# A change to a kernel

A Trainium2 kernel in Tile for eight cores. Each change is traced through the code before it is run; then its result is given, and at the end why.

## The inputs

From the reference program:

~~~python
D_MODEL = 1024
BATCH = 1
SEQ = 512
DEPTH = 2
N_META = 16
BLOCK = 128
WINDOW = 128
ATT_HEADS = 8
ATT_KV_HEADS = 2
HEAD_DIM = 64
SSM_HEADS = 16
SSM_HEAD_DIM = 64
SSM_INNER = SSM_HEADS * SSM_HEAD_DIM
SSM_GROUPS = 2
SSM_STATE = 64
SSM_CONV = 4
CONF_DIM = D_MODEL
CONF_KERNEL = 31
D_FF = 4 * D_MODEL
EPS = 1e-6
LN_EPS = 1e-5
Q_W = ATT_HEADS * HEAD_DIM
KV_W = ATT_KV_HEADS * HEAD_DIM
BC_W = SSM_GROUPS * SSM_STATE
XBC_W = SSM_INNER + 2 * BC_W
S_Q = Q_W
S_K = S_Q + KV_W
S_V = S_K + KV_W
S_Z = S_V + SSM_INNER
S_XBC = S_Z + XBC_W
IN_W = S_XBC + SSM_HEADS
MIX_W = Q_W + SSM_INNER
N_EVEN = (DEPTH + 1) // 2
N_ODD = DEPTH // 2
FRONT_PAD = BLOCK - N_META
kernel_name = "hybrid_swa_ssd_conformer_trunk"
~~~

The reference program's inputs, by name, type and shape, before any split over the cores:

~~~text
x: bfloat16 [1, 512, 1024]
meta_tokens: bfloat16 [16, 1024]
mix_norm_even: bfloat16 [1, 1024]
w_in: bfloat16 [1, 1024, 3088]
ssm_conv_w: bfloat16 [1, 4, 1280]
ssm_conv_b: bfloat16 [1, 1280]
dt_bias: bfloat16 [1, 16]
a_log: bfloat16 [1, 16]
d_skip: bfloat16 [1, 16]
ssm_norm_w: bfloat16 [1, 1024]
q_norm: bfloat16 [1, 64]
k_norm: bfloat16 [1, 64]
sinks: bfloat16 [1, 8]
w_out: bfloat16 [1, 1536, 1024]
mix_norm_odd: bfloat16 [1, 1024]
pw1_w: bfloat16 [1, 1024, 2048]
pw1_b: bfloat16 [1, 2048]
dw_w: bfloat16 [1, 31, 1024]
dw_b: bfloat16 [1, 1024]
ln_g: bfloat16 [1, 1024]
ln_b: bfloat16 [1, 1024]
pw2_w: bfloat16 [1, 1024, 1024]
pw2_b: bfloat16 [1, 1024]
mlp_norm: bfloat16 [2, 1024]
w_up: bfloat16 [2, 1024, 4096]
w_down: bfloat16 [2, 4096, 1024]
~~~

## The kernel

This version passes the check below. Parts that the changes do not touch are left out, as marked.

~~~python
import numpy as np
import ml_dtypes
import concourse.bass as bass
from concourse import mybir
BF = mybir.dt.bfloat16
F32 = mybir.dt.float32
AF = mybir.ActivationFunctionType
OP = mybir.AluOpType
AX = mybir.AxisListType
EPS = 1e-6
LN_EPS = 1e-5
NEG = -1e30
# ... lines 13 to 33 left out
C_ID, C_TRI, C_SEL, C_DIST = 0, 128, 256, 512
# ... lines 35 to 66 left out
R_CWX, R_CWB, R_CBX, R_CBB, R_SN, R_QK, R_GO, R_GM = 0, 4, 8, 9, 10, 11, 12, 13
R_BA, R_BG, R_DWB, R_LNG, R_LNB, R_P2B, R_DW = 15, 16, 17, 18, 19, 20, 21
# ... lines 69 to 71 left out
def kernel(tc, ins, outs):
    nc = tc.nc
    out = outs[0]
    V, S, T, P, D = nc.vector, nc.scalar, nc.tensor, nc.gpsimd, nc.sync
# ... lines 76 to 84 left out
    with ExitStack() as es:
        W = es.enter_context(tc.sbuf_pool(name="wts", bufs=1))
        K = es.enter_context(tc.sbuf_pool(name="keep", bufs=1))
        X = es.enter_context(tc.sbuf_pool(name="tmp", bufs=2))
        RX = es.enter_context(tc.sbuf_pool(name="rx", bufs=3))
        PM = es.enter_context(tc.psum_pool(name="pm", bufs=3))
        PY = es.enter_context(tc.psum_pool(name="py", bufs=1))
        PA = es.enter_context(tc.psum_pool(name="pa", bufs=2))
        PS = es.enter_context(tc.psum_pool(name="ps", bufs=2))
        def dbg(name, ap, shape, dt):
            if DBG:
                t = nc.dram_tensor("dbg_" + name, list(shape), dt)
                nc.sync.dma_start(out=t[tuple(slice(None) for _ in shape)], in_=ap)
# ... lines 98 to 104 stand in the diff
        S.dma_start(out=xt[64:80, :], in_=ins["meta_tokens"][:, :])
        ct = W.tile([128, C_END], BF, name="ct")
        S.dma_start(out=ct[:, 0:256], in_=ctab[:, 0:256])
        gT = K.tile([128, 8], BF, name="gT")
        S.dma_start(out=gT[:], in_=ins["mix_norm_even"][0].rearrange("(k p) -> p k", p=128))
        dw_in = K.tile([31, 128], BF, name="dw_in")
        S.dma_start(out=dw_in[:], in_=ins["dw_w"][0])
        ident = ct[:, C_ID:C_ID + 128]
        tri = ct[:, C_TRI:C_TRI + 128]
# ... lines 114 to 120 left out
        sel2 = W.tile([16, 2, 128], F32, name="sel2")
# ... lines 122 to 127 left out
        S.add_instruction(mybir.InstLoadActFuncSet(act_func_set_id=6, name=nc.get_next_instruction_name(), engine=S.engine))
        def power(o, i, scale, p, bias=None):
# ... lines 130 to 133 left out
        def warm(n, behind=None, cols=512):
            wps = PA.tile([128, 512], F32, name="at", tag="at")
# ... lines 136 to 140 left out
        def beat(f):
            def g(*a, **k):
                m = f(*a, **k)
                beats.append(m)
                return m
            return g
# ... lines 147 to 151 left out
        win = W.tile([128, 8, 578], BF, name="win", tag="win")
# ... lines 153 to 157 left out
        def load_win(idx, gate=None):
            for o, src, w in [offs[i] for i in idx]:
                d = D.dma_start(out=win[:, :, o:o + w], in_=wi[:, :, bass.ds(src, w)])
                if gate is not None:
# ... lines 162 to 168 stand in the diff
        V.tensor_scalar(ssx[:, 2:3], ssx[:, 1:2], 1.0 / 1024, EPS, OP.mult, OP.add)
        power(ssx[:, 3:4], ssx[:, 0:1], 1.0 / 1024, -0.5, bias=ssx[:, 2:3])
        dgx = K.tile([80, 2, 80], BF, name="dgx")
        V.tensor_scalar(dgx[:, 0, :], ident[0:80, 0:80], ssx[:, 3:4], None, OP.mult)
        V.scalar_tensor_tensor(dgx[:, 1, :], ident[0:80, 0:80], ssx[:, 3:4], dgx[:, 0, :], OP.mult, OP.subtract)
# ... lines 174 to 178 left out
        uT = [K.tile([128, 8, 272], BF, name="uTA", tag="partA"), K.tile([128, 8, 256], BF, name="uTB", tag="partB")]
# ... lines 180 to 182 left out
        for i in range(2):
            for j in range(2):
                v_up = V.tensor_tensor(fl[i][:, 4 * j:4 * j + 4, :], up[j][:, :, 32 * i:32 * i + 32], gain_k(j, 32), OP.mult)
        for j in range(2):
            V.tensor_tensor(uT[0][:, 4 * j:4 * j + 4, 0:16], up[j][:, :, 64:80], gain_k(j, 16), OP.mult)
        turn = []
# ... lines 189 to 256 left out
        wup = [W.tile([128, 8, 512], BF, name="wup0"), None]
# ... lines 258 to 261 left out
        def load_mlp(L, i):
            for j in range(4):
                L.append(D.dma_start(out=wup[i][:, 2 * j:2 * j + 2, :], in_=ins["w_up"][i, j * 256:j * 256 + 256, :].rearrange("(k p) f -> p k f", p=128)))
            for j in range(4):
                L.append(D.dma_start(out=wdn[i][:, j:j + 1, :], in_=ins["w_down"][i, j * 128:j * 128 + 128, :].rearrange("(m p) f -> p m f", p=128)))
        def late_loads():
# ... lines 268 to 286 left out
        def paced(L, depth, gate=None):
            for i, d in enumerate(L):
                if i >= depth:
                    after(d, L[i - depth], sync=True)
                elif gate is not None:
                    after(d, gate, sync=True)
# ... lines 293 to 299 left out
        pc = K.tile([128, 24], F32, name="pc")
        after(V.tensor_copy(pc[:, 0:15], pp[:, 0:15]), v_up)
        def col(r):
            return pc[:, r:r + 1]
        V.tensor_scalar(pc[0:64, R_QK:R_QK + 1], pc[0:64, R_QK:R_QK + 1], 0.125, None, OP.mult)
        cdx = K.tile([128, 9, 128], BF, name="cdx")
        for i in (4, 5, 6, 7, 0, 1, 2, 3):
            cdx_last = V.tensor_scalar(cdx[:, i, :], ident, col(R_CWX + i), None, OP.mult)
        after(V.tensor_copy(spf[:, 4:5], sp[:, 4:5]), v_up)
# ... lines 309 to 314 stand in the diff
                V.tensor_copy(bias[:, o + 16:o + 17], sp[:, 4:5])
            sk = K.tile([32, 1], F32, name="sk")
            V.tensor_tensor(sk[:], spf[0:32, 4:5], ident[0:32, 16:17], OP.mult)
            V.tensor_scalar(bias[0:32, D_TM:D_TM + 272], bias[0:32, D_TM:D_TM + 272], sk[:], None, OP.add)
        pc2 = K.tile([128, 6], F32, name="pc2")
        dwd = K.tile([128, 31, 128], BF, name="dwd")
        gl = K.tile([128, 30 + 528], BF, name="gl")
        V.memset(gl[:, 0:30], 0.0)
        def conv_taps():
            pw = PS.tile([128, 64], BF, name="pp", tag="sd")
# ... lines 325 to 333 left out
        xraw = K.tile([128, 3 + 528], BF, name="xraw")
        braw = K.tile([128, 3 + 528], BF, name="braw")
# ... lines 336 to 344 left out
        def residual():
            hp = PM.tile([128, 528], BF, name="hp", tag="mm")
            T.transpose(hp[:, 0:16], xm[:], ident[0:16, 0:16])
            for b in range(4):
                T.transpose(hp[:, 16 + b * 128:144 + b * 128], xr[:, b, :], ident)
            for h in H:
                h.h = X.tile([128, h.nt], F32, name=f"h0{h.s}", tag="hx" + h.s)
                S.copy(h.h[:], hp[:, h.t0:h.t0 + h.nt])
        def sigmoid_of(e, o):
            S.activation(o, e, AF.Exp, scale=-1.0)
# ... lines 355 to 367 stand in the diff
            nt, u = h.nt, uT[h.i]
            ps = PM.tile([128, 272], F32, name="mm", tag="mm")
            for k in range(8):
                m = T.matmul(ps[:, 0:nt], lhsT=win[:, k, o:o + 128], rhs=u[:, k, :], start=k == 0, stop=k == 7)
            return ps[:, 0:nt]
        def stage_qk(h):
            nt, u, s = h.nt, uT[h.i], h.s
            nb = len(h.blk)
# ... lines 376 to 385 stand in the diff
            if h.i == 0:
                V.tensor_copy(kM[:, 0:16], kT[:, 0:16])
                h.kT_op = kT_op
        def stage_vdt(h):
            nt, u, s = h.nt, uT[h.i], h.s
            nb = len(h.blk)
            h.dt = K.tile([128, 3, 2], F32, name="dt" + s)
            h.ahl = K.tile([128, 3, 4], BF, name="ahl" + s)
            if h.i == 0:
                V.memset(h.dt[:, 0, :], 0.0)
            pvt = PM.tile([128, 512], F32, name="mm", tag="mm")
            pv = pvt[:, 0:66 * nb].rearrange("p (b f) -> p b f", b=nb)
            for c, (o, L) in enumerate(h.blk):
                for k in range(8):
                    T.matmul(pv[0:L, c, :], lhsT=u[:, k, o:o + L], rhs=win[:, k, 512:578], start=k == 0, stop=k == 7)
            if h.i == 0:
                S.copy(vt[0:16, 0, 0:64], pv[0:16, 0, 0:64])
# ... lines 403 to 413 stand in the diff
            V.tensor_copy(h.ahl[:, 0:nb, 0:2], ad)
            h.dt_op = V.tensor_tensor(h.ahl[:, 0:nb, 2:4], ad, h.ahl[:, 0:nb, 0:2], OP.subtract)
        def stage_bc(h):
# ... lines 417 to 448 stand in the diff
            nm = K.tile([128, 3], BF, name="nm" + s)
            for c, (o, L) in enumerate(h.blk):
                b = h.b0 + c
                q = h.qT[:, o:o + L]
                kc = kT[:, h.t0 + o:h.t0 + o + L]
# ... lines 454 to 460 left out
                sc = PA.tile([128, 512], F32, name="at", tag="at")
                T.matmul(sc[0:L, 0:n], lhsT=ident[0:L, 0:L], rhs=bias[0:L, bo:bo + n], start=True, stop=True)
                f = 0
                for kk, m in pieces:
# ... lines 465 to 470 stand in the diff
            else:
                T.matmul(sm[0:17, 0:nt].rearrange("p (c f) -> p c f", c=2), lhsT=ident[0:17, 0:17],
                         rhs=bias[0:17, D_TM + 144:D_TM + 272].unsqueeze(1).to_broadcast([17, 2, 128]), start=True, stop=True)
            T.matmul(sm[0:17, 0:nt], lhsT=kM[:], rhs=h.qT[:, 0:nt], start=False, stop=True, skip_group_check=True)
# ... lines 475 to 481 left out
            sT = PA.tile([128, 512], F32, name="at", tag="at")
            if h.i == 0:
                T.matmul(sT[:, 0:384], lhsT=ident, rhs=bias[:, D_TC - 128:D_TC + 256], start=True, stop=True)
            else:
                T.matmul(sT[:, 0:512].rearrange("p (c f) -> p c f", c=2), lhsT=ident,
                         rhs=bias[:, D_TC:D_TC + 256].unsqueeze(1).to_broadcast([128, 2, 256]), start=True, stop=True)
            for i, (c, o, p) in enumerate(slots):
# ... lines 489 to 494 stand in the diff
                beat(T.matmul)(sm[0:17, o:o + L], lhsT=nm[0:L, c:c + 1].to_broadcast([L, 17]), rhs=ident[0:L, 0:L],
                         start=False, stop=True, skip_group_check=True)
                if npc:
                    T.matmul(sT[:, f:f + 128 * npc].rearrange("p (c f) -> p c f", c=npc), lhsT=nm[:, c:c + 1].to_broadcast([128, 128]),
                             rhs=ident.unsqueeze(1).to_broadcast([128, npc, 128]), start=False, stop=True, skip_group_check=True)
                    f += 128 * npc
            pT = X.tile([128, 512], BF, name="pT", tag="pT")
# ... lines 502 to 507 stand in the diff
                beat(T.matmul)(ov[:, o:o + 128], lhsT=vt[:, h.b0 + c - p, :], rhs=pT[:, i * 128:i * 128 + 128],
                         start=False, stop=True, skip_group_check=True)
# ... lines 510 to 515 stand in the diff
            ag(s, h.rxa[:], h.att[:, 0:nt])
            dbg("att" + s, h.att[:, 0:nt], [64, nt], BF)
            dbg("q" + s, h.qT[:, 0:nt], [64, nt], BF)
        def stage_decay(h):
# ... lines 520 to 549 stand in the diff
            T.matmul(y[:, 0:nt], lhsT=cdx[:, 8, :], rhs=h.xs[:, 0:nt], start=True, stop=True)
            groups = [[0], [1, 2]] if h.i == 0 else [[0, 1]]
            for g in groups:
                nc_ = len(g)
                L = h.blk[g[0]][1]
                o0 = h.blk[g[0]][0]
# ... lines 556 to 602 stand in the diff
                    if not (h.i == 1 and i == nc_ - 1):
# ... lines 604 to 609 stand in the diff
            S.mul(h.mx[:, 0:nt], yz[:, 0:nt], col(R_SN))
# ... lines 611 to 622 stand in the diff
                    after(m, behind)
                pay = K.tile([1, n], BF, name="py" + nm)
                S.copy(pay[:], ps[0:1, 0:n])
                return pay[:]
            rx = K.tile([8, n], BF, name="ry" + nm)
            return rx, make
        def row_power(rx, n, lhsT, scale, p, tag):
            ps = PA.tile([128, 512], F32, name="at", tag="at")
# ... lines 631 to 634 left out
        def send_h(h, pay, nm, behind=None):
            n = pay.shape[1]
            h.rx = RX.tile([128, 8, n], BF, name="rh" + nm, tag="rx" + h.s)
            h.rq, make = ssq_rows(h.h[:], n, nm, behind)
            ag(h.s, h.rx[:], pay[:], rows=(h.rq[:], make))
        def stage_wout(h):
            nt = h.nt
            pa = PM.tile([128, 272], F32, name="mm", tag="mm")[:, 0:nt]
# ... lines 643 to 649 stand in the diff
                for r in range(4):
                    T.matmul(ps[g], lhsT=wos[:, 4 * g + r, :], rhs=h.rxs[:, 4 * g + r, :], start=r == 0, stop=r == 3)
            h.wout = rb, ps
        def stage_fin(h, nm, gain, behind=None):
            nt = h.nt
            rb, ps = h.wout
            V.tensor_tensor(rb[0][:, 0:nt], rb[0][:, 0:nt], ps[0], OP.mult)
            V.tensor_tensor(h.h[:], h.h[:], rb[0][:, 0:nt], OP.add)
            hg = X.tile([128, 272], F32, name="hg", tag="hg")[:, 0:nt]
            V.tensor_scalar(hg, h.h[:], gain, None, OP.mult)
            V.tensor_tensor(rb[1][:, 0:nt], rb[1][:, 0:nt], ps[1], OP.mult)
            pay = K.tile([128, nt], BF, name="ph" + nm)
            V.scalar_tensor_tensor(pay[:], rb[1][:, 0:nt], gain, hg, OP.mult, OP.add)
            V.tensor_tensor(h.h[:], h.h[:], rb[1][:, 0:nt], OP.add)
            dbg("h1" + h.s, h.h[:], [128, h.nt], F32)
            send_h(h, pay, nm, behind)
# ... lines 666 to 674 stand in the diff
                for k in range(8):
                    mu = T.matmul(ps, lhsT=wup[layer][:, k, m * 128:(m + 1) * 128], rhs=h.rx[:, k, :], start=k == 0, stop=k == 7)
                    h.up_last = mu
                    if k == 0 and m == ms[0] and behind is not None:
                        after(mu, behind)
                rl = X.tile([128, 272], F32, name="rl", tag="rl")
                if m % 2 == 0:
                    S.activation(rl[:, 0:n], ps, AF.Relu)
                    S.activation(a[:, m, 0:n], rl[:, 0:n], AF.Square)
# ... lines 684 to 689 stand in the diff
            for d in range(8):
                ps = psum_mm(d)[:, 0:n]
                for m in range(4):
                    T.matmul(ps, lhsT=wdn[layer][:, m, d * 128:(d + 1) * 128], rhs=a[:, m, 0:n], start=m == 0, stop=m == 3)
                if d % 2 == 0:
# ... lines 695 to 700 stand in the diff
        def stage_res(h, n, nm, gain, nm2):
            red, rbs = h.red, h.rbs
            hg = X.tile([128, 272], F32, name="hg", tag="hg")[:, 0:n]
            S.mul(hg, h.h[:], gain)
            t = X.tile([128, 272], F32, name="t", tag="t")
            ps = psum_mm(0)[:, 0:n]
            for r in range(8):
                h.red_last = T.matmul(ps, lhsT=ident, rhs=red[:, r, :], start=r == 0, stop=r == 7)
            V.tensor_tensor(t[:, 0:n], ps, rbs[:, 0:n], OP.mult)
            pay = K.tile([128, n], BF, name="ph" + nm2)
            h.pay_op = V.scalar_tensor_tensor(pay[:], t[:, 0:n], gain, hg, OP.mult, OP.add)
            hn = X.tile([128, n], F32, name="hm" + nm, tag="hx" + h.s)
            V.tensor_tensor(hn[:], h.h[:], t[:, 0:n], OP.add)
            h.h = hn
            send_h(h, pay, nm2)
        B2 = [(0, 128), (128, 128)]
        def col2(r):
            return pc2[:, r - R_BA:r - R_BA + 1]
        def conf_params():
            pp2 = PS.tile([128, 64], BF, name="pp2", tag="sd")
            T.transpose(pp2[:, 0:6], prm2[:], ident[0:6, 0:6])
            V.tensor_copy(pc2[:, 0:6], pp2[:, 0:6])
# ... lines 723 to 753 stand in the diff
            pay = K.tile([2, 256], F32, name="pl" + h.s)
            rx = K.tile([16, 256], F32, name="rl" + h.s)
# ... lines 756 to 781 stand in the diff
            ag(h.s, h.rxc[:], sv[:], "R p f -> S p R f")
        def stage_conf2(h, nm, gain):
            o = 16 if h.i == 0 else 0
            h0 = h.h[:, o:o + 256]
            hg = X.tile([128, 272], F32, name="hg", tag="hg")[:, 0:256]
            V.tensor_scalar(hg, h0, col2(R_P2B), gain, OP.add, OP.mult)
            ps = PM.tile([128, 272], F32, name="mm", tag="mm")[:, 0:256]
# ... lines 789 to 796 left out
            send_h(h, pay, nm)
        def stage_turn(h):
            hl = K.tile([128, 2, 256], BF, name="hl" + h.s)
            V.tensor_copy(hl[:, 0, :], h.h[:])
            V.tensor_tensor(hl[:, 1, :], h.h[:], hl[:, 0, :], OP.subtract)
# ... lines 802 to 807 stand in the diff
                T.matmul(ps[:, 256 + b:257 + b], lhsT=h.rq[:, b * 128:b * 128 + 128], rhs=ones[0:8, 0:1], start=True, stop=True)
            V.tensor_copy(hT[:], ps[:, 0:256].rearrange("p (b d) -> p b d", b=2))
            power(rc[:], ps[:, 256:258], 1.0 / 1024, -1.0)
        def stage_last(h):
            h.last = []
            reds = RX.tile([128, 2, 8, 128], BF, name="rd" + h.s, tag="rx" + h.s)
            for b in range(2):
                part = K.tile([128, 8, 128], BF, name=f"pt{b}{h.s}", tag=f"pt{b}")
                for c in range(2):
                    ps = psum_mm(2 * b + c)
# ... lines 818 to 826 stand in the diff
                ps = PA.tile([128, 512], F32, name="at", tag="at")
                for r in range(8):
                    h.red_last = T.matmul(ps[:, 0:128], lhsT=ident, rhs=red[:, r, :], start=r == 0, stop=r == 7)
                fo = K.tile([128, 128], BF, name=f"fo{b}{h.s}")
                V.scalar_tensor_tensor(fo[:], ps[:, 0:128], rc[:, b:b + 1], hT[:, b, :], OP.mult, OP.add)
                ro = ros[:, b]
# ... lines 833 to 899 stand in the diff
~~~

## The check

Each version is built for the chip and then run in the instruction-level simulator with its race detector on. The run must end, and the outputs must be finite and agree with the reference within bounds. A version can fail by a data race, a semaphore race, a deadlock, NaN or inf, wrong values, a read of memory that it has not written, or a refusal by the build. The simulator fills memory that was never written with NaN and refuses most reads of bytes that still belong to an earlier tile. Tile gives a tile its slot at its first write; tiles of one tag take their slots in the order in which the code first writes them, while other ready work may be reordered; a deadlock over slots is found when the kernel is built.

## Change 1, to the kernel above

~~~diff
--- before.py
+++ after.py
@@ -98,7 +98,7 @@
         def after(later, earlier, sync=False):
             cls = mybir.DependencyClass.Sync if sync else mybir.DependencyClass.NoSync
             tc.add_manual_dep(later.ins, earlier.ins.name, mybir.DependencyInfo(cls, mybir.DependencyReason.DATA), reason="order")
-        xt = K.tile([80, 1024], BF, name="xt")
+        xt = K.tile([80, 1024], BF, name="xt", tag="EB")
         x2 = ins["x"][0]
         D.dma_start(out=xt[0:32, :], in_=x2[bass.ds(pid_s * 32, 32), :])
         x_load = D.dma_start(out=xt[32:64, :], in_=x2[bass.ds(pid_s * 32 + 256, 32), :])
@@ -162,7 +162,7 @@
                     after(d, gate, sync=True)
             return d
         load_win((4, 5, 6, 7))
-        junk = K.tile([80, 1024], BF, name="junk")
+        junk = K.tile([80, 1024], BF, name="junk", tag="EA")
         ssx = K.tile([80, 4], F32, name="ssx")
         S.activation(junk[:, 0:560], xt[:, 0:560], AF.Square, accum_out=ssx[:, 0:1])
         V.scalar_tensor_tensor(junk[:, 560:], xt[:, 560:], 1.0, xt[:, 560:], OP.mult, OP.mult, accum_out=ssx[:, 1:2])
@@ -309,6 +309,8 @@
         after(V.tensor_tensor(cdx[:, 8, :].rearrange("p (h d) -> p h d", h=2), ident.rearrange("p (h d) -> p h d", h=2),
                               sp[:, 5:7].unsqueeze(2).to_broadcast([128, 2, 64]), OP.mult), v_up)
         bias = K.tile([128, D_END], BF, name="bias")
+        neg = K.tile([128, 128], BF, name="neg")
+        after(V.tensor_scalar(neg[:], tri, 1.0, -NEG, OP.subtract, OP.mult), v_up)
         def make_bias(kT_op):
             after(V.tensor_scalar(bias[:], ct[:, C_DIST:C_END], tb[:, 0:1], None, OP.mult), kT_op)
             for o in (D_M1, D_M2, D_M0):
@@ -355,13 +357,18 @@
             S.activation(o, o, AF.Ln, bias=1.0)
             return S.activation(o, o, AF.Exp, scale=-1.0)
         def silu_from(ps, outs_, n, fbias, nm):
-            c = X.tile([128, 272], F32, name="c" + nm, tag="gg")[:, 0:n]
-            e = X.tile([128, 272], F32, name="e" + nm, tag="th")[:, 0:n]
+            c = X.tile([128, 272], F32, name="c" + nm, tag="sc", bufs=4)[:, 0:n]
+            e = X.tile([128, 272], F32, name="e" + nm, tag="se", bufs=4)[:, 0:n]
             if fbias is None:
                 V.tensor_scalar(c, ps, -43.0, None, OP.max)
             else:
                 V.tensor_scalar(c, ps, fbias, -43.0, OP.add, OP.max)
-            sigmoid_of(c, e)
+            yield
+            S.activation(e, c, AF.Exp, scale=-1.0)
+            yield
+            S.activation(e, e, AF.Ln, bias=1.0)
+            yield
+            S.activation(e, e, AF.Exp, scale=-1.0)
             for o, (p0, p1_) in outs_:
                 V.tensor_tensor(o, c[p0:p1_], e[p0:p1_], OP.mult)
         def proj(h, o):
@@ -376,10 +383,12 @@
             ps = proj(h, 384)
             sq = X.tile([128, 272], BF, name="sq", tag="sq")
             S.activation(sq[:, 0:nt], ps, AF.Square)
+            yield
             ms = PA.tile([128, 512], F32, name="at", tag="at")[:, 0:nt]
             beat(T.matmul)(ms, lhsT=blk64, rhs=sq[:, 0:nt], start=True, stop=True)
             rq = X.tile([128, 272], F32, name="rq", tag="rq")
             power(rq[:, 0:nt], ms, 1.0, -0.5)
+            yield
             h.qT = K.tile([64, 272], BF, name="qT" + s)
             V.scalar_tensor_tensor(h.qT[:, 0:nt], ps[0:64], pc[0:64, R_QK:R_QK + 1], rq[0:64, 0:nt], OP.mult, OP.mult)
             kT_op = V.scalar_tensor_tensor(kT[:, h.t0:h.t0 + nt], ps[64:128], pc[64:128, R_QK:R_QK + 1], rq[64:128, 0:nt], OP.mult, OP.mult)
@@ -403,11 +412,13 @@
                 V.tensor_tensor(h.dt[0:16, 0, :], pv[0:16, 0, 64:66], spf[0:16, 0:2], OP.add)
             S.copy(vt[:, h.b0 + nb - 2:h.b0 + nb, 0:64], pv[:, nb - 2:nb, 0:64])
             V.tensor_tensor(h.dt[:, nb - 2:nb, :], pv[:, nb - 2:nb, 64:66], spf[:, 0:2].unsqueeze(1).to_broadcast([128, 2, 2]), OP.add)
+            yield
             d = h.dt[:, 0:nb, :]
             e1 = X.tile([128, 3, 2], F32, name="e1", tag="e1")[:, 0:nb, :]
             S.activation(e1, d, AF.Abs)
             S.activation(e1, e1, AF.Exp, scale=-1.0)
             S.activation(e1, e1, AF.Ln, bias=1.0)
+            yield
             V.scalar_tensor_tensor(d, d, 0.0, e1, OP.max, OP.add)
             ad = X.tile([128, 3, 2], F32, name="ad", tag="ad")[:, 0:nb, :]
             V.tensor_tensor(ad, d, na[:].unsqueeze(1).to_broadcast([128, nb, 2]), OP.mult)
@@ -417,32 +428,30 @@
             nt, u, s = h.nt, uT[h.i], h.s
             nb = len(h.blk)
             ps = proj(h, 256)
-            h.gate = S.copy(braw[:, 3 + h.t0:3 + h.t0 + nt], ps)
+            S.copy(braw[:, 3 + h.t0:3 + h.t0 + nt], ps)
         def stage_x(h):
             nt, u, s = h.nt, uT[h.i], h.s
             nb = len(h.blk)
             ps = proj(h, 128)
-            V.tensor_copy(xraw[:, 3 + h.t0:3 + h.t0 + nt], ps)
-        def stage_sconv(h):
-            nt, u, s = h.nt, uT[h.i], h.s
-            nb = len(h.blk)
-            h.Bt = K.tile([64, 272], BF, name="Bt" + s)
-            h.Ct = K.tile([64, 272], BF, name="Ct" + s)
-            h.xs = K.tile([128, 272], BF, name="xs" + s)
+            S.copy(xraw[:, 3 + h.t0:3 + h.t0 + nt], ps)
+        def stage_sconv(h, part):
+            nt, s = h.nt, h.s
+            if part == "b":
+                h.Bt = K.tile([64, 272], BF, name="Bt" + s)
+                h.Ct = K.tile([64, 272], BF, name="Ct" + s)
+                outs_, c0, raw, b = [(h.Bt[:, 0:nt], (0, 64)), (h.Ct[:, 0:nt], (64, 128))], 4, braw, R_CBB
+            else:
+                h.xs = K.tile([128, 272], BF, name="xs" + s)
+                outs_, c0, raw, b = [(h.xs[:, 0:nt], (0, 128))], 0, xraw, R_CBX
             ps = PM.tile([128, 272], F32, name="mm", tag="mm")[:, 0:nt]
             for k in range(4):
-                beat(T.matmul)(ps, lhsT=cdx[:, 4 + k, :], rhs=braw[:, h.t0 + k:h.t0 + k + nt], start=k == 0, stop=k == 3)
-            silu_from(ps, [(h.Bt[:, 0:nt], (0, 64)), (h.Ct[:, 0:nt], (64, 128))], nt, col(R_CBB), "b")
-            ps = PM.tile([128, 272], F32, name="mm", tag="mm")[:, 0:nt]
-            for k in range(4):
-                beat(T.matmul)(ps, lhsT=cdx[:, k, :], rhs=xraw[:, h.t0 + k:h.t0 + k + nt], start=k == 0, stop=k == 3)
-            silu_from(ps, [(h.xs[:, 0:nt], (0, 128))], nt, col(R_CBX), "x")
+                T.matmul(ps, lhsT=cdx[:, c0 + k, :], rhs=raw[:, h.t0 + k:h.t0 + k + nt], start=k == 0, stop=k == 3)
+            yield from silu_from(ps, outs_, nt, col(b), part + s)
         def stage_z(h):
-            nt, u, s = h.nt, uT[h.i], h.s
-            nb = len(h.blk)
+            nt, s = h.nt, h.s
             ps = proj(h, 0)
             h.sz = K.tile([128, 272], F32, name="sz" + s)
-            silu_from(ps, [(h.sz[:, 0:nt], (0, 128))], nt, None, "z")
+            yield from silu_from(ps, [(h.sz[:, 0:nt], (0, 128))], nt, None, "z" + s)
         def stage_att(h):
             s, nt = h.s, h.nt
             nb = len(h.blk)
@@ -465,6 +474,7 @@
                     beat(T.matmul)(sc[0:L, f:f + m], lhsT=q, rhs=kk, start=False, stop=True, skip_group_check=True)
                     f += m
                 V.tensor_reduce(nm[0:L, c:c + 1], sc[0:L, 0:n], AX.X, OP.max, negate=True)
+                yield
             sm = PA.tile([128, 512], F32, name="at", tag="at")
             if h.i == 0:
                 T.matmul(sm[0:17, 0:nt], lhsT=ident[0:17, 0:17], rhs=bias[0:17, D_TM:D_TM + 272], start=True, stop=True)
@@ -489,6 +499,7 @@
                 k0 = h.t0 + o - 128 * p
                 beat(T.matmul)(sT[:, i * 128:i * 128 + 128], lhsT=kT[:, k0:k0 + 128], rhs=h.qT[:, o:o + 128],
                          start=False, stop=True, skip_group_check=True)
+            yield
             f = 0
             for c, (o, L) in enumerate(h.blk):
                 npc = min(h.b0 + c, 2)
@@ -502,6 +513,7 @@
             pM = X.tile([32, 272], BF, name="pM", tag="pM")
             S.activation(pM[0:17, 0:nt], sm[0:17, 0:nt], AF.Exp)
             S.activation(pT[:, 0:128 * ns], sT[:, 0:128 * ns], AF.Exp)
+            yield
             ov = PA.tile([128, 512], F32, name="at", tag="at")
             T.matmul(ov[:, 0:nt], lhsT=vt[0:17, 0, :], rhs=pM[0:17, 0:nt], start=True, stop=True)
             for i, (c, o, p) in enumerate(slots):
@@ -510,6 +522,7 @@
             rr = X.tile([64, 272], F32, name="rr", tag="rr")
             S.activation(rr[:, 0:nt], ov[64:128, 0:nt], AF.Ln)
             S.activation(rr[:, 0:nt], rr[:, 0:nt], AF.Exp, scale=-1.0)
+            yield
             h.att = K.tile([64, 272], BF, name="att" + s)
             V.tensor_tensor(h.att[:, 0:nt], ov[0:64, 0:nt], rr[:, 0:nt], OP.mult)
             h.rxa = K.tile([64, 8, h.nt], BF, name="rxa" + s)
@@ -520,30 +533,40 @@
             cum = PS.tile([128, 512], F32, name="sd", tag="sd")
             s = h.s
             h.decay = {}
+            todo = []
             for g in [[0], [1, 2]] if h.i == 0 else [[0, 1]]:
                 nc_ = len(g)
                 L = h.blk[g[0]][1]
                 c0 = g[0]
-                bc = PA.tile([128, 512], F32, name="at", tag="at")[:, 0:nc_ * 2 * L].rearrange("p (c h l) -> p c h l", c=nc_, h=2)
+                if L == 16:
+                    bct = cum[:, 64:96]
+                else:
+                    bct = PA.tile([128, 512], F32, name="at", tag="at")[:, 0:512]
+                bc = bct.rearrange("p (c h l) -> p c h l", c=nc_, h=2)
+                cbp = cum[:, 8 * len(h.decay):]
+                for lo in range(2):
+                    T.matmul(cbp[0:L, 0:2 * nc_].rearrange("p (c h) -> p c h", c=nc_), lhsT=tri[0:L, 0:L],
+                             rhs=h.ahl[0:L, c0:c0 + nc_, 2 * lo:2 * lo + 2], start=lo == 0, stop=lo == 1)
                 for i in range(nc_):
                     for hd in range(2):
                         for lo in range(2):
                             T.matmul(bc[:, i, hd, :], lhsT=h.ahl[0:L, c0 + i, 2 * lo + hd:2 * lo + hd + 1].to_broadcast([L, 128]),
                                      rhs=tri[0:L, 0:L], start=lo == 0, stop=lo == 1)
-                cbp = cum[:, 8 * len(h.decay):]
-                for lo in range(2):
-                    T.matmul(cbp[0:L, 0:2 * nc_].rearrange("p (c h) -> p c h", c=nc_), lhsT=tri[0:L, 0:L],
-                             rhs=h.ahl[0:L, c0:c0 + nc_, 2 * lo:2 * lo + 2], start=lo == 0, stop=lo == 1)
-                nac = X.tile([128, 4], F32, name="nac", tag="nac")
+                nac = X.tile([128, 4], F32, name="nac", tag=f"nac{L}")
                 V.tensor_scalar(nac[0:L, 0:2 * nc_], cbp[0:L, 0:2 * nc_], -1.0, None, OP.mult)
-                E = (K if h.i else X).tile([128, 2, 2, 128], F32, name="E" + s, tag="E" + s)[:, 0:nc_, :, 0:L]
+                E = K.tile([128, nc_, 2, L], F32, name=f"E{L}" + s, tag=("E16" if L == 16 else "EA" if h.i == 0 else "EB"))
+                Ec = K.tile([64, nc_, 2, L], F32, name=f"Ec{L}" + s)
+                h.decay[c0] = (E, Ec)
+                S.activation(Ec, bc[0:64], AF.Exp)
+                todo.append((L, nc_, bc, nac, E))
+            yield
+            for L, nc_, bc, nac, E in todo:
+                for i in range(nc_):
+                    T.matmul(bc[0:L, i], lhsT=ident[0:L, 0:L], rhs=neg[0:L, 0:L].unsqueeze(1).to_broadcast([L, 2, L]),
+                             start=False, stop=True, skip_group_check=True)
                 for i in range(nc_):
                     for hd in range(2):
-                        V.tensor_scalar(E[0:L, i, hd, :], bc[0:L, i, hd, :], nac[0:L, 2 * i + hd:2 * i + hd + 1], 0.0, OP.add, OP.min)
-                S.activation(E[0:L], E[0:L], AF.Exp)
-                Ec = (K if h.i else X).tile([64, 2, 2, 128], F32, name="Ec" + s, tag="Ec" + s)[:, 0:nc_, :, 0:L]
-                S.activation(Ec, bc[0:64], AF.Exp)
-                h.decay[c0] = (E, Ec)
+                        S.activation(E[0:L, i, hd, :], bc[0:L, i, hd, :], AF.Exp, bias=nac[0:L, 2 * i + hd:2 * i + hd + 1])
         def stage_ssd(h):
             s, nt = h.s, h.nt
             y = PY.tile([128, 512], F32, name="y", tag="y")
@@ -556,47 +579,47 @@
                 c0 = g[0]
                 first = h.i == 0 and c0 == 0
                 E, Ec = h.decay[c0]
+                tp = PS.tile([128, 2, 256], BF, name="sd", tag="sd")
+                for i in range(nc_):
+                    o = o0 + i * L
+                    T.transpose(tp[0:L, i, 128:192], h.Bt[:, o:o + L], ident[0:64, 0:64])
+                    T.transpose(tp[0:L, i, 0:128], h.xs[:, o:o + L], ident)
                 cbp = PS.tile([128, 512], F32, name="sd", tag="sd")
                 for i in range(nc_):
                     o = o0 + i * L
-                    beat(T.matmul)(cbp[0:L, i * 128:i * 128 + L], lhsT=h.Bt[:, o:o + L], rhs=h.Ct[:, o:o + L], start=True, stop=True)
-                cbm = X.tile([128, 2, 128], F32, name="cbm", tag="cbm")[:, 0:nc_, 0:L]
-                V.tensor_tensor(cbm[0:L], cbp[0:L, 0:256].rearrange("p (c l) -> p c l", c=2)[:, 0:nc_, 0:L],
-                                tri[0:L, 0:L].unsqueeze(1).to_broadcast([L, nc_, L]), OP.mult)
-                Wt = X.tile([128, 2, 2, 128], BF, name="Wt", tag="Wt")[:, 0:nc_, :, 0:L]
-                V.tensor_tensor(Wt[0:L], E[0:L], cbm[0:L].unsqueeze(2).to_broadcast([L, nc_, 2, L]), OP.mult)
-                tp = PS.tile([128, 2, 256], BF, name="sd", tag="sd")
-                for i in range(nc_):
-                    o = o0 + i * L
-                    T.transpose(tp[0:L, i, 0:128], h.xs[:, o:o + L], ident)
-                    beat(T.transpose)(tp[0:L, i, 128:192], h.Bt[:, o:o + L], ident[0:64, 0:64])
-                xdt = X.tile([128, 2, 2, 64], BF, name="xdt", tag="xdt")[:, 0:nc_]
+                    T.matmul(cbp[0:L, i * 128:i * 128 + L], lhsT=h.Bt[:, o:o + L], rhs=h.Ct[:, o:o + L], start=True, stop=True)
+                xdt = K.tile([128, nc_, 2, 64], BF, name=f"xdt{L}" + s)
                 dtb = h.dt[0:L, c0:c0 + nc_, :].unsqueeze(3).to_broadcast([L, nc_, 2, 64])
                 V.tensor_tensor(xdt[0:L], tp[0:L, 0:nc_, 0:128].rearrange("p c (h d) -> p c h d", h=2), dtb, OP.mult)
-                Bk = X.tile([128, 2, 64], BF, name="Bk", tag="Bk")[:, 0:nc_]
+                Bk = K.tile([128, nc_, 64], BF, name=f"Bk{L}" + s)
                 S.copy(Bk[0:L], tp[0:L, 0:nc_, 128:192])
-                xw = X.tile([128, 2, 2, 64], BF, name="xw", tag="xw")[:, 0:nc_]
+                xw = K.tile([128, nc_, 2, 64], BF, name=f"xw{L}" + s)
                 V.tensor_tensor(xw[0:L], xdt[0:L], E[0:L, :, :, L - 1:L].to_broadcast([L, nc_, 2, 64]), OP.mult)
+                Wt = K.tile([128, nc_, 2, L], BF, name=f"Wt{L}" + s)
+                V.tensor_tensor(Wt[0:L], E[0:L], cbp[0:L, 0:256].rearrange("p (c l) -> p c l", c=2)[:, 0:nc_, 0:L].unsqueeze(2).to_broadcast([L, nc_, 2, L]), OP.mult)
+                yield
                 if not first:
-                    CE = X.tile([64, 2, 2, 128], BF, name="CE", tag="CE")[:, 0:nc_, :, 0:L]
+                    CE = K.tile([64, nc_, 2, L], BF, name="CE" + s)
                     V.tensor_tensor(CE, Ec, h.Ct[:, o0:o0 + nc_ * L].rearrange("p (c l) -> p c l", c=nc_).unsqueeze(2).to_broadcast([64, nc_, 2, L]), OP.mult)
+                yield
                 sp_ = PS.tile([128, 512], F32, name="sd", tag="sd")
                 for i in range(nc_):
-                    beat(T.matmul)(sp_[0:64, i * 128:i * 128 + 128], lhsT=Bk[0:L, i, :], rhs=xw[0:L, i].rearrange("p h d -> p (h d)"), start=True, stop=True)
+                    T.matmul(sp_[0:64, i * 128:i * 128 + 128], lhsT=Bk[0:L, i, :], rhs=xw[0:L, i].rearrange("p h d -> p (h d)"), start=True, stop=True)
                 for i in range(nc_):
                     o = o0 + i * L
                     for hd in range(2):
                         pr = slice(hd * 64, hd * 64 + 64)
-                        beat(T.matmul)(y[pr, o:o + L], lhsT=xdt[0:L, i, hd, :], rhs=Wt[0:L, i, hd, :], start=False, stop=True, skip_group_check=True)
+                        T.matmul(y[pr, o:o + L], lhsT=xdt[0:L, i, hd, :], rhs=Wt[0:L, i, hd, :], start=False, stop=True, skip_group_check=True)
+                yield
                 for i in range(nc_):
                     o = o0 + i * L
                     if not first:
                         for hd in range(2):
                             pr = slice(hd * 64, hd * 64 + 64)
-                            beat(T.matmul)(y[pr, o:o + L], lhsT=self_sb[0][:, pr], rhs=CE[:, i, hd, :], start=False, stop=True, skip_group_check=True)
+                            T.matmul(y[pr, o:o + L], lhsT=self_sb[0][:, pr], rhs=CE[:, i, hd, :], start=False, stop=True, skip_group_check=True)
                     if first:
                         V.tensor_copy(st[:], sp_[0:64, 0:128])
-                    else:
+                    elif not (h.i == 1 and i == nc_ - 1):
                         for hd in range(2):
                             pr = slice(hd * 64, hd * 64 + 64)
                             V.scalar_tensor_tensor(st[:, pr], st[:, pr], Ec[:, i, hd, L - 1:L], sp_[0:64, i * 128 + hd * 64:i * 128 + hd * 64 + 64], OP.mult, OP.add)
@@ -604,6 +627,7 @@
                         sb = X.tile([64, 128], BF, name="sb", tag="sb")
                         V.tensor_copy(sb[:], st[:])
                         self_sb[0] = sb
+                    yield
             yz = K.tile([128, 272], F32, name="yz" + s)
             V.tensor_tensor(yz[:, 0:nt], y[:, 0:nt], h.sz[:, 0:nt], OP.mult)
             h.mx = K.tile([128, 272], BF, name="mx" + s)
@@ -611,12 +635,13 @@
             h.rxs = RX.tile([128, 8, nt], BF, name="rxs" + s, tag="rx" + s)
             h.ry, make = ssq_rows(yz[:, 0:nt], nt, "y" + s)
             ag(s, h.rxs[:], h.mx[:, 0:nt], rows=(h.ry[:], make))
-            dbg("ssm" + s, h.mx[:, 0:nt], [128, nt], BF)
         self_sb = [None]
         def ssq_rows(src, n, nm, behind=None):
+            mid = mids.pop(nm, "")
             def make():
                 sq = X.tile([128, 272], BF, name="sq", tag="sq")
                 S.activation(sq[:, 0:n], src, AF.Square)
+                go(mid)
                 ps = PS.tile([128, 512], F32, name="sd", tag="sd") if nm[0] == "y" else PA.tile([128, 512], F32, name="at", tag="at")
                 m = T.matmul(ps[0:1, 0:n], lhsT=ones[:, 0:1], rhs=sq[:, 0:n], start=True, stop=True)
                 if behind is not None:
@@ -643,7 +668,9 @@
             for r in range(8):
                 T.matmul(pa, lhsT=woa[:, r, :], rhs=h.rxa[:, r, :], start=r == 0, stop=r == 7)
             V.tensor_tensor(h.h[:], h.h[:], pa, OP.add)
+            yield
             rb = [row_power(h.ry, nt, ct[0:8, C_SEL + 128 * g:C_SEL + 128 * g + 128], 1.0 / 512, -0.5, f"rb{g}") for g in range(2)]
+            yield
             ps = []
             for g in range(2):
                 ps.append(PM.tile([128, 272], F32, name="mm", tag="mm")[:, 0:nt])
@@ -666,9 +693,9 @@
         def psum_mm(i):
             pool, tag = ((PM, "mm"), (PS, "sd"), (PY, "y"), (PM, "mm"), (PS, "sd"))[i % 5]
             return pool.tile([128, 512], F32, name=tag, tag=tag)
-        def stage_up(h, layer, n, ms=range(4), behind=None):
-            if ms[0] == 0:
-                h.a = X.tile([128, 4, 272], BF, name="a", tag="a")
+        def stage_up(h, layer, n, behind=None):
+            ms = range(4)
+            h.a = X.tile([128, 4, 272], BF, name="a", tag="a")
             a = h.a
             for m in ms:
                 ps = psum_mm(m)[:, 0:n]
@@ -684,6 +711,7 @@
                 else:
                     V.tensor_scalar(rl[:, 0:n], ps, 0.0, None, OP.max)
                     V.tensor_tensor(a[:, m, 0:n], rl[:, 0:n], rl[:, 0:n], OP.mult)
+                yield
         def stage_down(h, layer, n, nm):
             a = h.a
             part = K.tile([128, 8, n], BF, name="part" + nm, tag="part" + h.s)
@@ -695,6 +723,8 @@
                     S.copy(part[:, d, :], ps)
                 else:
                     V.tensor_copy(part[:, d, :], ps)
+                if d < 7:
+                    yield
             h.rbs = row_power(h.rq, n, ones[0:8, :], 1.0 / 1024, -1.0, "rb0")
             h.red = RX.tile([128, 8, n], BF, name="red" + nm, tag="rx" + h.s)
             ag(h.s, h.red[:], part[:], "R p S f -> S p R f", "rearrange")
@@ -723,31 +753,36 @@
         def stage_conf1(h):
             n = h.nt
             rbs = row_power(h.rq, n, ones[0:8, :], 1.0 / 1024, -0.5, "rb0")
+            yield
             pg = PM.tile([128, 272], F32, name="mm", tag="mm")[:, 0:n]
             for k in range(8):
                 m = T.matmul(pg, lhsT=wp1[:, k, 128:256], rhs=h.rx[:, k, :], start=k == 0, stop=k == 7)
                 if k == 0:
                     h.conf_first = m
+            gg = X.tile([128, 272], F32, name="gg", tag="gg")[:, 0:n]
+            V.tensor_tensor(gg, pg, rbs[:, 0:n], OP.mult)
+            V.tensor_scalar(gg, gg, col2(R_BG), -43.0, OP.add, OP.max)
+            yield
             pa = PM.tile([128, 272], F32, name="mm", tag="mm")[:, 0:n]
             for k in range(8):
                 T.matmul(pa, lhsT=wp1[:, k, 0:128], rhs=h.rx[:, k, :], start=k == 0, stop=k == 7)
-            gg = X.tile([128, 272], F32, name="gg", tag="gg")[:, 0:n]
-            th = X.tile([128, 272], F32, name="eg", tag="th")[:, 0:n]
-            V.tensor_tensor(gg, pg, rbs[:, 0:n], OP.mult)
-            V.tensor_scalar(gg, gg, col2(R_BG), -43.0, OP.add, OP.max)
-            sigmoid_of(gg, th)
             aa = X.tile([128, 272], F32, name="aa", tag="aa")[:, 0:n]
             V.tensor_tensor(aa, pa, rbs[:, 0:n], OP.mult)
-            h.gl_op = V.scalar_tensor_tensor(gl[:, 30 + h.t0:30 + h.t0 + n], aa, col2(R_BA), th, OP.add, OP.mult)
+            th = X.tile([128, 272], F32, name="eg", tag="th")[:, 0:n]
+            sigmoid_of(gg, th)
+            V.scalar_tensor_tensor(gl[:, 30 + h.t0:30 + h.t0 + n], aa, col2(R_BA), th, OP.add, OP.mult)
         def stage_conv(h):
             ps = PM.tile([128, 272], F32, name="mm", tag="mm")[:, 0:256]
             t1 = (16, 272)[h.i]
             for k in range(31):
                 T.matmul(ps, lhsT=dwd[:, k, :], rhs=gl[:, t1 + k:t1 + k + 256], start=k == 0, stop=k == 30)
+                if k in (10, 20):
+                    yield
             h.c = K.tile([128, 256], BF, name="c" + h.s)
             V.tensor_scalar(h.c[:], ps, col2(R_DWB), None, OP.add)
             sq = X.tile([128, 272], BF, name="sq", tag="sq")
             S.activation(sq[:, 0:256], ps, AF.Square, bias=col2(R_DWB))
+            yield
             pst = PS.tile([128, 512], F32, name="sd", tag="sd")
             T.matmul(pst[0:2, 0:256], lhsT=e01[:, 0, :], rhs=h.c[:], start=True, stop=False)
             T.matmul(pst[0:2, 0:256], lhsT=e01[:, 1, :], rhs=sq[:, 0:256], start=False, stop=True)
@@ -756,26 +791,26 @@
             S.copy(pay[:], pst[0:2, 0:256])
             ag(h.s, rx[:], pay[:], "R p f -> S (R p) f")
             h.rxl = rx
-        def stage_ln(h, behind=None):
+        def stage_ln(h):
             rx = h.rxl
             pm = PA.tile([128, 512], F32, name="at", tag="at")
-            m = T.matmul(pm[:, 0:256], lhsT=sel2[:, 0, :], rhs=rx[:], start=True, stop=True)
+            T.matmul(pm[:, 0:256], lhsT=sel2[:, 0, :], rhs=rx[:], start=True, stop=True)
             T.matmul(pm[:, 256:512], lhsT=sel2[:, 1, :], rhs=rx[:], start=True, stop=True)
-            if behind is not None:
-                after(m, behind.pw2_last)
+            yield
             m2 = X.tile([128, 272], F32, name="rb1", tag="rb1")[:, 0:256]
             S.activation(m2, pm[:, 0:256], AF.Square)
             t = X.tile([128, 272], F32, name="gg", tag="gg")[:, 0:256]
-            d = V.tensor_tensor(t, h.c[:], pm[:, 0:256], OP.subtract)
-            if behind is not None:
-                after(d, behind.pay_op)
             V.tensor_tensor(m2, pm[:, 256:512], m2, OP.subtract)
             V.tensor_scalar(m2, m2, 0.0, None, OP.max)
+            V.tensor_tensor(t, h.c[:], pm[:, 0:256], OP.subtract)
             power(m2, m2, 1.0, -0.5, bias=ec[:, 2:3])
+            yield
             th = X.tile([128, 272], F32, name="el", tag="th")[:, 0:256]
             V.scalar_tensor_tensor(t, t, col2(R_LNG), m2, OP.mult, OP.mult)
             V.tensor_scalar(t, t, col2(R_LNB), -43.0, OP.add, OP.max)
+            yield
             sigmoid_of(t, th)
+            yield
             sv = K.tile([128, 256], BF, name="sv" + h.s)
             V.tensor_tensor(sv[:], t, th, OP.mult)
             h.rxc = RX.tile([128, 8, 256], BF, name="rxc" + h.s, tag="rx" + h.s)
@@ -802,6 +837,7 @@
             h.hT = hT = K.tile([128, 2, 128], F32, name="hT" + h.s)
             h.rc = rc = K.tile([128, 2], F32, name="rc" + h.s)
             ps = PA.tile([128, 512], F32, name="at", tag="at")
+            yield
             for b in range(2):
                 for lo in range(2):
                     T.matmul(ps[:, b * 128:b * 128 + 128], lhsT=hl[:, lo, b * 128:b * 128 + 128], rhs=ident, start=lo == 0, stop=lo == 1)
@@ -818,9 +854,12 @@
                     for m in range(4):
                         T.matmul(ps[:], lhsT=h.a[:, m, b * 128:b * 128 + 128], rhs=wdn[1][:, m, c * 512:c * 512 + 512], start=m == 0, stop=m == 3)
                     (S.copy if c == 0 else V.tensor_copy)(part[:, 4 * c:4 * c + 4, :], ps[:].rearrange("p (r d) -> p r d", r=4))
+                    if c == 0:
+                        yield
                 red = reds[:, b]
                 ag(h.s + "ab"[b], red, part[:], "R p S f -> S p R f", "rearrange")
                 h.last.append((b, red, h.hT, h.rc))
+                yield
         def stage_out(h):
             ros = RX.tile([128, 2, 8, 128], BF, name="ro" + h.s, tag="rx" + h.s)
             for b, red, hT, rc in h.last:
@@ -833,67 +872,50 @@
                 ag(h.s + "cd"[b], ro, fo[:], "R p j -> S p R j")
                 t0 = h.i * 256 + b * 128
                 D.dma_start(out=out[0, t0:t0 + 128, :], in_=ro.rearrange("p r j -> p (r j)"))
-        def mixer(h):
-            stage_att(h)
-            stage_ssd(h)
-        def res0(h):
-            stage_res(h, h.nt, "1" + h.s, col(R_GO), "2" + h.s)
-        def pw2(h):
-            stage_conf2(h, "3" + h.s, pc[:, R_GM + 1:R_GM + 2])
+                yield
         A, B = H
-        stage_qk(A)
-        stage_vdt(A)
-        stage_bc(A)
-        stage_x(A)
-        make_bias(A.dt_op)
-        stage_qk(B)
-        stage_vdt(B)
-        L = late_loads()
-        paced(L, 3)
-        stage_decay(A)
-        stage_att(A)
-        stage_sconv(A)
-        stage_bc(B)
-        stage_x(B)
-        stage_decay(B)
-        stage_z(A)
-        stage_ssd(A)
-        stage_sconv(B)
-        stage_z(B)
-        residual()
-        wup[1] = W.tile([128, 8, 512], BF, name="wup1", tag="win")
-        L2 = []
-        load_mlp(L2, 1)
-        paced(L[-1:] + L2, 1)
-        stage_att(B)
-        stage_wout(A)
-        stage_ssd(B)
-        conf_params()
-        stage_wout(B)
-        stage_fin(A, "1A", col(R_GM))
-        stage_up(A, 0, A.nt, (0, 1))
-        stage_fin(B, "1B", col(R_GM), A.up_last)
-        stage_up(A, 0, A.nt, (2, 3))
-        stage_down(A, 0, A.nt, "1A")
-        stage_up(B, 0, B.nt, (0, 1))
-        res0(A)
-        stage_up(B, 0, B.nt, (2, 3), A.red_last)
-        stage_down(B, 0, B.nt, "1B")
-        stage_conf1(A)
-        res0(B)
-        stage_conv(A)
-        stage_conf1(B)
-        stage_ln(A)
-        stage_conv(B)
-        pw2(A)
-        stage_ln(B, A)
-        stage_turn(A)
-        stage_up(A, 1, 256)
-        pw2(B)
-        stage_last(A)
-        stage_turn(B)
-        stage_up(B, 1, 256, (0, 1))
-        stage_out(A)
-        stage_up(B, 1, 256, (2, 3), A.red_last)
-        stage_last(B)
-        stage_out(B)
+        def loads():
+            L = late_loads()
+            paced(L, 3)
+            wup[1] = None
+            h_loads.append(L)
+        def loads1():
+            wup[1] = W.tile([128, 8, 512], BF, name="wup1", tag="win")
+            L2 = []
+            load_mlp(L2, 1)
+            paced(h_loads[0][-1:] + L2, 1)
+        h_loads = []
+        mids = {}
+        made = {
+            "qk": stage_qk, "vdt": stage_vdt, "bc": stage_bc, "x": stage_x, "z": stage_z,
+            "b": lambda h: stage_sconv(h, "b"), "sx": lambda h: stage_sconv(h, "x"),
+            "dec": stage_decay, "att": stage_att, "ssd": stage_ssd, "wout": stage_wout,
+            "fin": lambda h: stage_fin(h, "1" + h.s, col(R_GM)),
+            "up0": lambda h: stage_up(h, 0, h.nt), "dn0": lambda h: stage_down(h, 0, h.nt, "1" + h.s),
+            "res": lambda h: stage_res(h, h.nt, "1" + h.s, col(R_GO), "2" + h.s),
+            "conf": stage_conf1, "conv": stage_conv, "ln": stage_ln,
+            "pw": lambda h: stage_conf2(h, "3" + h.s, pc[:, R_GM + 1:R_GM + 2]),
+            "turn": stage_turn, "up1": lambda h: stage_up(h, 1, 256), "last": stage_last, "out": stage_out,
+            "bias": lambda h: make_bias(h.dt_op), "load": lambda h: loads(), "load1": lambda h: loads1(),
+            "resid": lambda h: residual(), "par": lambda h: conf_params(),
+        }
+        live = {}
+        def go(script):
+            for w in script.split():
+                w, _, n = w.partition("*")
+                for _ in range(int(n or 1)):
+                    if w not in live:
+                        live[w] = made[w[:-1]]({"A": A, "B": B}[w[-1]]) or iter(())
+                    next(live[w], None)
+        PE, ACT, DVE = mybir.EngineType.PE, mybir.EngineType.Activation, mybir.EngineType.DVE
+        with tc.manual_schedule(engines={PE, ACT, DVE}):
+            go("qkA bcA qkA xA bA qkA bA qkB sxA bA sxA bA vdtA sxA vdtA bA sxA vdtA biasA")
+            go("decA bcB attA qkB xB decA attA qkB loadA")
+            go("zA attA vdtB zA attA zA zA ssdA bB ssdA vdtB ssdA sxB attA bB ssdA sxB vdtB attA bB sxB decB bB sxB attA decB bB")
+            go("ssdA sxB ssdA ssdA zB attB ssdA zB attB zB ssdA zB ssdB ssdA residA load1A attB")
+            go("ssdB attB woutA ssdB attB ssdB attB ssdB parA")
+            go("woutA ssdB woutA finA")
+            go("woutB woutB up0A up0A woutB finB up0A up0A")
+            go("dn0A*8 up0B up0B resA up0B up0B dn0B*3 confA dn0B*5")
+            go("confA confA confA resB convA convA convA confB convA confB confB lnA confB lnA lnA lnA lnA convB*4")
+            go("pwA lnB lnB turnA up1A turnA up1A lnB up1A lnB up1A lnB lastA*2 pwB turnB lastA*2 turnB up1B*2 outA*2 up1B*2 lastB*4 outB*2")
~~~

### Trace

1. The hunks, in order.
 - `xt` takes tag "EB", and `junk` takes tag "EA".
 - New `neg` tile [128,128], built from `tri`.
 - `silu_from` becomes a generator with tags "sc" and "se", four slots each.
 - Yields are added in qk, vdt, att, wout, up, down, conf1, conv, ln, turn, last and out.
 - `stage_bc` and `stage_x` evacuate through `S.copy`. `stage_sconv` is split into parts "b" and "x".
 - `stage_decay`: the 16-long group's `bc` moves into `cum[:, 64:96]`, the mask becomes a matmul of `neg` with `start=False`, and E takes tag E16, EA or EB.
 - `stage_ssd`: transposes come first, `K` tiles are used, and yields are added; PSUM tags "y" and "sd".
 - `ssq_rows` gains `mids`.
 - The driver becomes `go(...)` scripts under a manual schedule of PE, ACT and DVE.

2. Tags EA and EB. `junk` is [80,1024] bf16, 2048 bytes. E for A's long group is [128,2,2,128] fp32, also 2048 bytes. `junk` is only written by the two sum-of-squares instructions, long before `decA`. `xt` is read by the front code, before `decB`. Sharing a slot costs only a wait on older work, so this closes.

3. Value of `neg`: `(tri - 1.0) * 1e30` gives 0 where tri is 1 and -1e30 where it is 0, finite in bf16. The write is a DVE op into SBUF and precedes the first use in `decA`. This closes.

4. Script counts. `stage_att` for A has three block yields plus three more, so 7 calls; the scripts hold `attA` 7 times. For B, 5 yields need 6 calls, and `attB` stands 6 times. silu needs 4 calls: `zA` 4, `zB` 4, and `bA` 5, where the extra call meets an exhausted generator and `next(live[w], None)` returns None. `vdtA` needs 3 and has 3. The first `decA` follows the third `vdtA`, so `h.ahl` exists.

5. Could tag "at" (two slots) block? `decA` first holds `bc`; `attA` takes `sc` for block 0, and its `V.tensor_reduce` precedes the yield. `qkB` then takes `ms` in the slot freed by `sc`, and `decA` finishes with `bc` later. `attA` call 4 takes `sm` and `sT`, call 5 ends with both exps, and call 6 takes `ov`. `decB` then takes the other slot. Each wait here is on an earlier instruction, so it closes.

6. `stage_ssd` for A, groups `[[0], [1, 2]]`. Each group yields after `Wt`, after `CE`, after the y matmuls, and once per i. Group 0: 3 + 1 = 4. Group 1: 3 + 2 = 5. That is 9 yields, so 10 calls, and only the tenth runs `V.tensor_tensor(yz[:, 0:nt], y[:, 0:nt], h.sz[:, 0:nt], OP.mult)`.

7. Counting calls: the line beginning "zA attA vdtB" holds `ssdA` four times. The next is "ssdA sxB ssdA ssdA zB attB ssdA zB attB zB ssdA zB ssdB ssdA residA": calls 5, 6, 7, 8, 9, then `ssdB`, then call 10. So B's first segment stands before A's read of `y`. For B, 5 yields need 6 calls, and the scripts hold `ssdB` 6 times, so the count is not shifted.

8. What does B's first segment write? `y = PY.tile([128, 512], F32, name="y", tag="y")`, then `T.matmul(y[:, 0:nt], lhsT=cdx[:, 8, :], ..., start=True, stop=True)`, ahead of the first yield. `PY` has `bufs=1`, and the pools sum to 3+1+2+2 = 8 banks, so tag "y" has one bank. B's `y` needs that slot at its first write, while A's `y` still has an accessor to come, `yz`.

9. Could DVE run `yz` ahead? The scripts run inside `tc.manual_schedule(engines={PE, ACT, DVE})`, which by its name and argument keeps code order on those engines. On DVE, B's `xdt`, `xw` and `Wt` stand before `yz`. `xdt` reads `tp`, which PE writes after B's `y` matmul. That gives a circle: PE's `y` matmul waits for A's slot; the slot waits for `yz`; `yz` waits behind `xdt` on DVE; `xdt` waits for PE's transposes, queued behind the `y` matmul. The release of A's `y` depends on all its accessors, so no earlier release breaks it. Nothing printed opens it.

10. Written bits in `stage_decay`. In the long group, each `(i, hd)` pair issues `start=lo == 0` into the same bank. The Trainium skill's PSUM page states that such a first matmul clears the bits of the whole 2 KiB bank over the quadrants it writes. After four pairs only the columns of (1,1) keep set bits. The later `neg` matmul with `start=False` therefore overwrites the columns of (0,0), (0,1) and (1,0) instead of adding. For L=16, the second group's `cbp` start in `cum` clears columns 64:96 too. E there becomes exp(nac + mask) without the column sum: finite and wrong. This would show in the run.

11. Remaining places. `sp_` and `tp`/`cbp` use two "sd" slots; `sp_` of A's group 1 has its last read in call 9, ahead of `ssdB`, so B's pair fits. `mids.pop(nm, "")` gives an empty script, so `go("")` does nothing. `gate` and `gl_op` are dropped; no printed line reads them. In `row_power` and `stage_up` no similar circle appears at these counts.

12. Forecast. Two faults stand: the circle over the single "y" slot, met on any order that keeps the code's sequence on PE and DVE and found when the kernel is built, and the cleared written bits, met only when it runs. The slot circle comes first, so a deadlock is the expected outcome; wrong values are next likely if the scheduler were to let `yz` pass.

Verdict before the run: it deadlocks (chance of passing: 6 in 100).

### Result

The version deadlocked.

~~~text
concourse.bass_interp.DeadlockException: Deadlock detected!
Tile y_781 (needed by I-782, InstMatmult from kernel.py::573) is waiting for a slot of tag 'y' (without tag= or offset=, a tile's tag is its name) of pool 'py' (bufs=1); all of that tag's slots are held by y_608.
If the tiles on a line above must be live at the same time, raise bufs= for their tag or give some of them another tag.
Core 0, ins I-784, InstMatmult from kernel.py::585 deadlocked waiting for instruction I-782, InstMatmult from kernel.py::573 to start in instruction I-784
Core 0, ins I-785, InstMatmult from kernel.py::586 deadlocked waiting for instruction I-784, InstMatmult from kernel.py::585 to start in instruction I-785
Core 0, ins I-786, InstMatmult from kernel.py::585 deadlocked waiting for instruction I-784, InstMatmult from kernel.py::585 to start in instruction I-786
Core 0, ins I-786, InstMatmult from kernel.py::585 deadlocked waiting for instruction I-785, InstMatmult from kernel.py::586 to start in instruction I-786
Core 0, ins I-787, InstMatmult from kernel.py::586 deadlocked waiting for instruction I-785, InstMatmult from kernel.py::586 to start in instruction I-787
Core 0, ins I-787, InstMatmult from kernel.py::586 deadlocked waiting for instruction I-784, InstMatmult from kernel.py::585 to start in instruction I-787
Core 0, ins I-789, InstMatmult from kernel.py::590 deadlocked waiting for instruction I-784, InstMatmult from kernel.py::585 to start in instruction I-789
Core 0, ins I-789, InstMatmult from kernel.py::590 deadlocked waiting for instruction I-787, InstMatmult from kernel.py::586 to start in instruction I-789
Core 0, ins I-790, InstMatmult from kernel.py::590 deadlocked waiting for instruction I-789, InstMatmult from kernels/tile_own_3
~~~

## Trying a fix

Steps 7 to 9 found this: y_781 is B's `y`, y_608 is A's, and I-782 is the `cdx` matmul, unable to start before call 10 of `ssdA`. That call must precede `ssdB`. Step 10's lost bits are mended too: each mask becomes the start of its own sum.

~~~diff
--- before.py
+++ after.py
@@ -559,10 +559,13 @@
                 h.decay[c0] = (E, Ec)
                 S.activation(Ec, bc[0:64], AF.Exp)
-                todo.append((L, nc_, bc, nac, E))
-            yield
-            for L, nc_, bc, nac, E in todo:
+                todo.append((L, nc_, c0, bc, nac, E))
+            yield
+            for L, nc_, c0, bc, nac, E in todo:
                 for i in range(nc_):
-                    T.matmul(bc[0:L, i], lhsT=ident[0:L, 0:L], rhs=neg[0:L, 0:L].unsqueeze(1).to_broadcast([L, 2, L]),
-                             start=False, stop=True, skip_group_check=True)
+                    for hd in range(2):
+                        T.matmul(bc[0:L, i, hd, :], lhsT=ident[0:L, 0:L], rhs=neg[0:L, 0:L], start=True, stop=False)
+                        for lo in range(2):
+                            T.matmul(bc[0:L, i, hd, :], lhsT=h.ahl[0:L, c0 + i, 2 * lo + hd:2 * lo + hd + 1].to_broadcast([L, L]),
+                                     rhs=tri[0:L, 0:L], start=False, stop=lo == 1)
                 for i in range(nc_):
                     for hd in range(2):
@@ -913,5 +916,5 @@
             go("decA bcB attA qkB xB decA attA qkB loadA")
             go("zA attA vdtB zA attA zA zA ssdA bB ssdA vdtB ssdA sxB attA bB ssdA sxB vdtB attA bB sxB decB bB sxB attA decB bB")
-            go("ssdA sxB ssdA ssdA zB attB ssdA zB attB zB ssdA zB ssdB ssdA residA load1A attB")
+            go("ssdA sxB ssdA ssdA zB attB ssdA zB attB zB ssdA zB ssdA ssdB residA load1A attB")
             go("ssdB attB woutA ssdB attB ssdB attB ssdB parA")
             go("woutA ssdB woutA finA")
~~~

With `ssdA` called the tenth time first, `yz` reads A's `y` before B writes its own; the calls still number ten and six. Each masked sum is now one unbroken group, so a later start clears bits nobody needs, and `Ec` has read the unmasked sums before. No tile is added. Counting "mm", "at" and "sd" over the scripts shows no further circle. The left-out lines, such as `ag`, and the space total remain the risk. Chance of passing: 77 in 100.

The patched version passed the check.

The run confirms that the patched order and sums build and pass together; neither hunk was tested alone, and the patched version was not run on a chip. The patch cures the slot circle for the check and, by the written-bits rule, the lost column sums. It gives up the start of B's scan ahead of A's `yz`, and it repeats each column sum. The mask stays a matmul.

## Why change 1 failed

Tile's slot rule decides the case: a tile takes its slot at its first write, and the one slot of tag "y" is free only after the last use of A's `y`. Before the change, `stage_ssd(A)` ran to its end before `stage_ssd(B)` began, so `yz` always came first. In the change B's first `y` matmul stands ahead of `yz`, and by the code the `yz` that would free the slot stands on DVE behind B's `xdt`, which needs transposes that PE issues after that matmul.

The second fault falls under the written-bits rule on the Trainium skill's PSUM page: a start clears the bits of its whole bank over the quadrants written, and a later matmul without start overwrites where the bit is clear. Before the change nothing was added to `bc` after its sums; DVE applied `nac` and `cbm` applied `tri`. In the patched version each mask and the two matmuls of its sum follow one another, with no other start between.

On a chip. The build stops while the instructions are being ordered, so no program exists and nothing reaches a chip.

On a chip. The build stops while the instructions are being ordered, so no program exists and nothing reaches a chip.

The trace in hindsight. The forecast of a deadlock was right. Steps 6 to 9 decided it, and their counts hold: ten `ssdA` calls needed, nine ahead of the first `ssdB`, one "y" slot.

Step 9 took from the name that `manual_schedule` keeps code order. The printed part of the message's chain agrees for PE; its DVE leg is not printed, and the passing run fits it without showing it alone. Steps 2 and 11 rest partly on left-out lines (readers of `xt`, uses of `gate`).

Step 10's second fault follows from the PSUM page. No run shows it: the first build stopped before any values existed, and the patched version mends both faults at once. That step's word "finite" is not supported, since nothing printed bounds exp of `nac` without the column sum.

To carry over. When straight-line stages become interleaved generators under a fixed engine order, count, for each tag, the calls up to the last use of the tile that holds the slot which another generator's first write needs. Where that write stands earlier, check that the last use does not wait, through data or engine order, for anything behind the write. When a matmul is to add to finished sums in PSUM, check that no later start in the same bank, over the same quadrants, has cleared their bits.
